# A change to a kernel

A Trainium2 kernel in raw Bass. Each change is traced through the code before it is run; then its result is given, and at the end why.

## The inputs

From the reference program:

~~~python
D_MODEL = 1024
BATCH = 1
SEQ = 512
DEPTH = 1
SSD_D_INNER = 1024
SSD_HEADDIM = 64
SSD_HEADS = SSD_D_INNER // SSD_HEADDIM
SSD_GROUPS = 2
SSD_HPG = SSD_HEADS // SSD_GROUPS
SSD_STATE = 128
CONV_WIDTH = 3
CHUNK = 128
SSD_CONV_DIM = SSD_D_INNER + 2 * SSD_GROUPS * SSD_STATE
MLA_HEADS = 16
QK_NOPE = 64
QK_ROPE = 32
V_HEAD = 64
Q_LORA = 384
KV_LORA = 256
Q_BLOCK = 128
ROPE_THETA = 10000.0
PEER_HEADS = 8
N_KEYS = 128
N_EXPERTS = N_KEYS * N_KEYS
KEY_HALF = 128
PEER_TOPK = 16
TOK_BLOCK = 128
EPS = 1e-6
IN_SIZES = (SSD_D_INNER, SSD_CONV_DIM, 2 * SSD_HEADS, Q_LORA, KV_LORA, QK_ROPE, 2 * D_MODEL)
IN_COLS = sum(IN_SIZES)
kernel_name = "hybrid_ssd_mla_peer_block"
_drawn_inputs = setup_inputs
def setup_inputs(seed: int = 0) -> dict:
    key = jax.random.key(seed)
    ks = jax.random.split(key, 32)
    f32 = jnp.float32
    nrm = lambda k, shape, scale: jax.random.normal(k, shape, f32) * scale
    gain = lambda k, n: 1.0 + 0.1 * jax.random.normal(k, (n,), f32)
    x = jax.random.normal(ks[0], (BATCH, SEQ, D_MODEL), f32)
    offsets = jax.random.randint(ks[1], (BATCH, 1), 0, 4096, dtype=jnp.int32)
    positions = offsets + jnp.arange(SEQ, dtype=jnp.int32)[None, :]
    dt_init_f = jnp.exp(jax.random.uniform(ks[6], (SSD_HEADS,), f32, math.log(1e-3), math.log(1e-1)))
    dt_init_b = jnp.exp(jax.random.uniform(ks[7], (SSD_HEADS,), f32, math.log(1e-3), math.log(1e-1)))
    inv_softplus = lambda t: t + jnp.log(-jnp.expm1(-t))
    return {
        "x": x,
        "positions": positions,
        "norm_mix_w": gain(ks[2], D_MODEL),
        "w_in": nrm(ks[3], (D_MODEL, IN_COLS), D_MODEL ** -0.5),
        "conv_w": nrm(ks[4], (CONV_WIDTH, SSD_CONV_DIM), CONV_WIDTH ** -0.5),
        "conv_b": nrm(ks[5], (SSD_CONV_DIM,), 0.02),
        "dt_bias_fwd": inv_softplus(dt_init_f),
        "dt_bias_bwd": inv_softplus(dt_init_b),
        "a_log_fwd": jnp.log(jax.random.uniform(ks[8], (SSD_HEADS,), f32, 1.0, 16.0)),
        "a_log_bwd": jnp.log(jax.random.uniform(ks[9], (SSD_HEADS,), f32, 1.0, 16.0)),
        "d_skip": gain(ks[10], SSD_HEADS),
        "ssd_norm_w": gain(ks[11], SSD_D_INNER),
        "q_a_norm_w": gain(ks[12], Q_LORA),
        "w_q_b": nrm(ks[13], (Q_LORA, MLA_HEADS * (QK_NOPE + QK_ROPE)), Q_LORA ** -0.5),
        "kv_a_norm_w": gain(ks[14], KV_LORA),
        "w_kv_b": nrm(ks[15], (KV_LORA, MLA_HEADS * (QK_NOPE + V_HEAD)), KV_LORA ** -0.5),
        "w_proj_ssd": nrm(ks[16], (SSD_D_INNER, D_MODEL), SSD_D_INNER ** -0.5),
        "w_proj_mla": nrm(ks[17], (MLA_HEADS * V_HEAD, D_MODEL), (MLA_HEADS * V_HEAD) ** -0.5),
        "w_out": nrm(ks[18], (D_MODEL, D_MODEL), D_MODEL ** -0.5),
        "norm_ffn_w": gain(ks[19], D_MODEL),
        "peer_w_q": nrm(ks[20], (D_MODEL, PEER_HEADS * 2 * KEY_HALF), D_MODEL ** -0.5),
        "peer_sub_keys": nrm(ks[21], (2, N_KEYS, KEY_HALF), KEY_HALF ** -0.5),
        "peer_u": nrm(ks[22], (N_EXPERTS, D_MODEL), D_MODEL ** -0.5),
        "peer_v": nrm(ks[23], (N_EXPERTS, D_MODEL), 0.5),
        "norm_final_w": gain(ks[24], D_MODEL),
    }
def setup_inputs(seed=0):
    import zlib
    import numpy as np
    out = dict(_drawn_inputs(seed))
    spreads = {}
    factors = {'q_a_norm_w': 3.229}
    for name, (base, spread) in spreads.items():
        noise = np.random.default_rng([zlib.crc32(name.encode()), seed]).standard_normal(out[name].shape)
        drawn = base * np.exp(spread * noise) if base else spread * noise
        out[name] = jnp.asarray(drawn.astype(out[name].dtype))
    for name, factor in factors.items():
        out[name] = (out[name] * factor).astype(out[name].dtype)
    return out
~~~

## The kernel

This version passes the check below. Parts that the changes do not touch are left out, as marked.

~~~python
import math
import numpy as np
import concourse.bass as bass
from concourse import mybir
F32 = mybir.dt.float32
F32R = mybir.dt.float32r
BF16 = mybir.dt.bfloat16
U32 = mybir.dt.uint32
I32 = mybir.dt.int32
ALU = mybir.AluOpType
ACT = mybir.ActivationFunctionType
AX_X = mybir.AxisListType.X
P = 128
EPS = 1e-6
CHUNK = 128
N_GROUPS = 2
HEADDIM = 64
QK_NOPE, QK_ROPE, V_HEAD = 64, 32, 64
QK = QK_NOPE + QK_ROPE
ROPE_THETA = 10000.0
# ... lines 21 to 26 stand in the diff
    def __init__(self, eng, sem):
        self.eng, self.sem, self.n, self.shift = eng, sem, 0, 0
    def did(self, ins):
        self.n += 1
        ins.then_inc(self.sem, 1)
        return self.n
    def wait(self, n=None):
        self.eng.wait_ge(self.sem, self.shift + (self.n if n is None else n))
# ... lines 35 to 47 stand in the diff
    D_INNER = ssd_norm_w.shape[0]
    HEADS = d_skip.shape[0]
    HPG = HEADS // N_GROUPS
    GD = D_INNER // N_GROUPS
    CONV_DIM = conv_b.shape[0]
    CT_N = CONV_DIM // P
    XS_CT = D_INNER // P
    Q_LORA, KV_LORA = q_a_norm_w.shape[0], kv_a_norm_w.shape[0]
    KQ, KKV = Q_LORA // P, KV_LORA // P
    A_HEADS = w_proj_mla.shape[0] // V_HEAD
# ... lines 58 to 61 left out
    P_HEADS = peer_w_q.shape[1] // (2 * P)
    N_I = peer_u.shape[0] // P
    SCALE = float(QK) ** -0.5
    assert S == 512 and D == 1024 and P_HEADS * TOPK == P and N_I == P and CHUNK == P
    def at(name, kb, shape, dt=F32):
        return nc.alloc_sbuf_tensor_at(name, shape, dt, offset=int((17 + kb) * KB))
    ident = at("ident", 0, [P, P])
# ... lines 69 to 71 left out
    iota = at("iota", 2, [P, P])
# ... lines 73 to 86 left out
    epsc = at("epsc", 10.75, [P, 4])
    rsum = at("rsum", 10.875, [P, 16])
    nmx = at("nmx", 10.9375, [P, 16])
    X = at("X", 12, [P, TT, D])
# ... lines 91 to 98 left out
    BT = at("BT", 140, [P, N_GROUPS, S])
# ... lines 100 to 127 left out
    QT = at("QT", 145, [P, 2, 2, S])
    KT = at("KT", 153, [P, 2, 2, S])
    Vt = at("Vt", 161, [P, 2, TT, 2, V_HEAD])
    Pr = at("Pr", 165, [P, 2, S])
    PT = at("PT", 169, [P, 2, TT, P])
    u2tok = at("u2tok", 108, [P, TT, D])
    rt = at("rt", 108, [P, 3, S])
    sc = at("sc", 124, [P, TT, 2 * P_HEADS, P])
    cur = at("cur", 156, [P, 2 * P_HEADS, P])
    pick = at("pick", 164, [P, 2 * P_HEADS, P])
    qT = at("qT", 172, [P, 2, S])
    cand = at("cand", 176, [P, P_HEADS, TOPK * TOPK])
    cand2 = at("cand2", 184, [P, P_HEADS, TOPK * TOPK])
    skraw = at("skraw", 192, [P, 2, P])
    skT = at("skT", 193, [P, 2, P])
    topv = at("topv", 194, [P, 2 * P_HEADS, TOPK])
    topi = at("topi", 195, [P, 2 * P_HEADS, TOPK], U32)
    topf = at("topf", 196, [P, 2 * P_HEADS, TOPK])
    best = at("best", 197, [P, P_HEADS, TOPK])
    bpos = at("bpos", 197.5, [P, P_HEADS, TOPK], U32)
    bab = at("bab", 198, [P, 2, P_HEADS, TOPK], U32)
# ... lines 149 to 174 stand in the diff
    def cols(w, lo, n):
        return w.rearrange("(k p) n -> p k n", p=P)[:, :, lo:lo + n]
    kvv = w_kv_b.rearrange("(k p) n -> p k n", p=P)
# ... lines 178 to 185 left out
    for j in range(2 * D // 256):
        chunks.append(("gate", j, cols(w_in, GATE0 + 256 * j, 256), KD, 256, "act"))
    for j in range(D // 256):
# ... lines 189 to 192 left out
    for j in range(D // 256):
        chunks.append(("pmla", j, cols(w_proj_mla, 256 * j, 256), KD, 256, "dve"))
    for j in range(D // 256):
# ... lines 196 to 198 left out
    NCH = len(chunks)
    first = {}
# ... lines 201 to 219 left out
    w_lo = sem("w_lo")
# ... lines 221 to 277 left out
    def act_turn(e, name, k, hi, col):
# ... lines 279 to 281 left out
        e.activation(hi, ps[:, ts_bank(n), :], ACT.Copy, scale=scale).then_inc(ts_hi, 1)
    def dve_turn(e, name, k, hi, lo, col):
# ... lines 284 to 286 left out
        e.scalar_tensor_tensor(out=lo, in0=ps[:, ts_bank(n), :], scalar=scale, in1=hi.bitcast(F32),
                               op0=ALU.mult, op1=ALU.subtract).then_inc(ts_lo, 1)
    def act_hi(e, c):
# ... lines 290 to 293 left out
        e.activation(part(wH, c), raw(c), ACT.Copy).then_inc(w_hi, 1)
    def dve_lo(e, c):
# ... lines 296 to 298 left out
        e.tensor_tensor(part(wL, c), raw(c), part(wH, c).bitcast(F32), ALU.subtract).then_inc(w_lo, 1)
    def pe_weights(e, c):
        e.wait_ge(w_lo, c + 1)
# ... lines 302 to 304 left out
    def product3(e, out_ap, pairs, first_mm=True, last_mm=True):
        n = 3 * len(pairs)
        i = 0
        for lh, ll, rh, rl in pairs:
            for a, b in ((lh, rh), (lh, rl), (ll, rh)):
                ins = e.matmul(out_ap, a, b, start=first_mm and i == 0, stop=last_mm and i == n - 1)
                i += 1
        return ins
    def pe_channels(e, c, hi, lo):
        pe_weights(e, c)
        wh, wl = part3(wH, c), part3(wL, c)
        for m in range(2):
            cs = slice(m * P, (m + 1) * P)
# ... lines 318 to 320 left out
    def pe_tokens(e, c, hi, lo):
# ... lines 322 to 324 left out
        for m in range(2):
            for h in range(2):
                ts = slice((2 * m + h) * P, (2 * m + h + 1) * P)
# ... lines 328 to 374 left out
    def over(ap, n):
        return ap.unsqueeze(2).broadcast_to([ap.shape[0], ap.shape[1], n])
# ... lines 377 to 388 left out
        for v, dst in ((dt_bias_fwd, dtb[:, 0:HEADS]), (dt_bias_bwd, dtb[:, HEADS:2 * HEADS]),
                       (a_log_fwd, aneg[:, 0:HEADS]), (a_log_bwd, aneg[:, HEADS:2 * HEADS]),
                       (d_skip, dsk[:]), (rope_inv, inv[:])):
# ... lines 392 to 436 left out
    def pe_front(e):
# ... lines 438 to 444 left out
        def turn_conv(ct):
            e.wait_ge(cact_done, ct + 1)
            wait_if(e, ct_out, ct - 1)
            src = cact[:, ct % 2, :] if ct < XS_CT else BT[:, ct - XS_CT, :]
# ... lines 449 to 475 left out
    def pe_ssd(e):
# ... lines 477 to 489 left out
        def rows(n):
            c, g, hf = n // 4, n // 2 % 2, n % 2
# ... lines 492 to 495 left out
            for d in range(2):
# ... lines 497 to 499 left out
                for h in range(4):
                    col = d * HEADS + g * HPG + hf * 4 + h
# ... lines 502 to 505 left out
        for n in range(4 * NSC):
            c, g, hf = n // 4, n // 2 % 2, n % 2
            tok = slice(c * P, (c + 1) * P)
# ... lines 509 to 679 left out
    def act_ssd(e):
        for n in range(4 * NSC):
# ... lines 682 to 684 left out
            for d in range(2):
                for h in range(4):
                    col = d * HEADS + g * HPG + hf * 4 + h
# ... lines 688 to 756 left out
    def dve_front(e, o):
# ... lines 758 to 779 left out
        o.did(e.scalar_tensor_tensor(out=trig[:, 3], in0=trig[:, 2], scalar=-1.0, in1=trig[:, 2], op0=ALU.mult, op1=ALU.max))
# ... lines 781 to 783 left out
        def conv_out(ct):
            e.wait_ge(ct_tr, ct + 1)
            dst = xtok[:, :, ct * P:(ct + 1) * P] if ct < XS_CT else Btok[:, :, (ct - XS_CT) * P:(ct - XS_CT + 1) * P]
            e.tensor_copy(dst, ps[:, 4 + ct % 2, :].rearrange("p (t n) -> p t n", t=TT)).then_inc(ct_out, 1)
        for c, (stage, j, *_) in enumerate(chunks[:first["pssd"]]):
# ... lines 789 to 846 left out
            if stage == "gate" and j == 2:
# ... lines 848 to 851 left out
                e.tensor_tensor(sdt[:, 5], ps[:, 6, 128:256].rearrange("p (t h) -> p t h", t=TT), sdt[:, 2],
                                ALU.subtract).then_inc(acs_out, 1)
# ... lines 854 to 863 left out
    def dve_ssd(e, o):
        e.wait_ge(gemm_done, 2 * first["pssd"])
        def fac(k, c, d):
            return over(sdt[:, k, c, d * HEADS:(d + 1) * HEADS], HD)
        for i in range(NSC - 1):
# ... lines 869 to 872 left out
            for d in range(2):
                c = i if d == 0 else NSC - 1 - i
                for g in range(N_GROUPS):
                    n = 4 * i + 2 * d + g
                    dst = prev[:, d, g, i, :]
                    if i == 0:
# ... lines 879 to 881 left out
                        e.tensor_copy(dst, ps[:, 6 + n % 2, :]).then_inc(st_out, 1)
# ... lines 883 to 887 left out
                    e.tensor_tensor(dst, ps[:, 6 + n % 2, :], dst, ALU.add).then_inc(st_out, 1)
        e.wait_ge(g_st[0], 16 * KD)
        e.wait_ge(g_st[1], 16 * KD)
        for n in range(4 * NSC):
            c, g, hf = n // 4, n // 2 % 2, n % 2
# ... lines 893 to 901 left out
            e.tensor_tensor(Mx[:, n % 2].rearrange("p d h n -> p (d h) n"), Lx[:, n % 2].rearrange("p d h n -> p (d h) n"),
                            CB[:, g, :].unsqueeze(1).broadcast_to([P, 8, P]), ALU.mult).then_inc(m_done, 1)
            if hf == 1:
# ... lines 905 to 913 left out
                o.wait()
# ... lines 915 to 940 left out
    def dve_attention(e, o):
# ... lines 942 to 945 left out
        o.wait()
        def rotate(u):
# ... lines 948 to 959 left out
            e.tensor_tensor(x1, rtmp[:, 0], rtmp[:, 1], ALU.subtract).then_inc(qrot_done, 1)
            e.tensor_tensor(x2, rtmp[:, 2], rtmp[:, 3], ALU.add).then_inc(qrot_done, 1)
# ... lines 962 to 975 left out
        def row_max(n):
            e.wait_ge(s_mm, n + 1)
            wait_if(e, e_done, n - 3)
            e.tensor_reduce(nmx[:, n % 4:n % 4 + 1], ps[:, 4 + n % 2, :], AX_X, ALU.max, negate=True).then_inc(mx_done, 1)
# ... lines 980 to 995 left out
    def dve_merge(e):
        for k in range(KD):
            dve_turn(e, "ym", k, actH[:, k, :], actL[:, k, :], None)
        for c in range(first["pmla"], first["out"]):
            if c > first["pmla"]:
                dve_lo(e, c + 1)
            for m in range(2):
# ... lines 1003 to 1007 left out
                e.tensor_tensor(mtmp[:, i % 2, :], mtmp[:, i % 2, :], mS[:, ct, :], ALU.add).then_inc(m_sum, 1)
                e.wait_ge(m_hi, ct + 1)
                e.tensor_tensor(mL[:, ct, :], mtmp[:, i % 2, :], mH[:, ct, :].bitcast(F32), ALU.subtract).then_inc(m_lo, 1)
        for c in range(first["out"], first["pq"]):
            dve_lo(e, c + 1)
            j = c - first["out"]
            for m in range(2):
                e.wait_ge(gemm_done, 2 * c + m + 1)
                dst = X[:, 2 * m:2 * m + 2, j * 256:(j + 1) * 256]
                e.tensor_tensor(dst, bank_tokens(c, m), dst, ALU.add).then_inc(out_dve, 1)
# ... lines 1018 to 1020 left out
    sc_mm = sem("sc_mm")
    sc_out = sem("sc_out")
    g_shift, g_exp = sem("g_shift"), sem("g_exp")
    r_done, r_tr, r_out = sem("r_done"), sem("r_tr"), sem("r_out")
    oh_done = sem("oh_done")
    gq_mm = sem("gq_mm")
# ... lines 1027 to 1033 stand in the diff
    t_hi = sem("t_hi")
    t_lo = sem("t_lo")
    h_mm = sem("h_mm")
    h_gelu = sem("h_gelu")
    w_mul = sem("w_mul")
    wt_hi = sem("wt_hi")
    wt_lo = sem("wt_lo")
    vt_hi = sem("vt_hi")
    vt_lo = sem("vt_lo")
    o_mm = sem("o_mm")
    o_add = sem("o_add")
    f_sq, f_rt, f_out, f_st = sem("f_sq"), sem("f_rt"), sem("f_out"), sem("f_st")
    NPQ = first["pq"]
    E_TILES = peer_u.shape[0] // P
    NITER = E_TILES // (2 * GRP)
    QPB = TB // 4
    def pe_routing(e):
# ... lines 1051 to 1054 left out
        for i in range(2):
            ins = e.transpose(ps[:, 6, i * P:(i + 1) * P], skraw[:, i, :], ident[:])
        ins.then_inc(sk_tr, 1)
        e.wait_ge(ts_lo, TS["u2"] + KD)
        def scores(c, m):
            s = 2 * (c - NPQ) + m
            e.wait_ge(out_act, taken[c][1] - 1 + m)
            wait_if(e, sc_out, s - 1)
# ... lines 1063 to 1067 left out
        for c in range(NPQ, NCH):
            pe_channels(e, c, actH[:], actL[:])
            if c > NPQ:
                scores(c - 1, 0)
# ... lines 1072 to 1083 stand in the diff
            wait_if(e, h_sq, t)
            if t == 0:
                e.wait_ge(ts_tr, TS["ym"] + KD)
            e.activation(u2tok[:, t, :], X[:, t, :], ACT.Square, accum_out=stat[:, t:t + 1]).then_inc(h_sq, 1)
        e.wait_ge(h_sq, TT)
        e.activation(stat[:, 4:8], stat[:, 0:4], ACT.Sqrt, bias=epsc[:, 0:1], scale=1.0 / D).then_inc(h_rt, 1)
        for k in range(KD):
            act_turn(e, "u2", k, actH[:, k, :], V_FFN)
        for c in range(NPQ, NCH):
            act_hi(e, c + 1)
            for m in range(2):
                e.wait_ge(gemm_done, 2 * c + m + 1)
# ... lines 1096 to 1104 stand in the diff
        for t in range(TT):
            e.tensor_scalar(u2tok[:, t, :], X[:, t, :], stat[:, 8 + t:9 + t], None, ALU.mult).then_inc(u2_tok, 1)
        for k in range(KD):
# ... lines 1108 to 1110 left out
        def scores_out(s):
            e.wait_ge(sc_mm, s + 1)
            e.tensor_copy(sc[:, :, s, :], ps[:, 4 + s % 2, :].rearrange("p (t n) -> p t n", t=TT)).then_inc(sc_out, 1)
        for c in range(NPQ, NCH):
            dve_lo(e, c + 1)
            if c > NPQ:
                scores_out(2 * (c - NPQ) - 2)
                scores_out(2 * (c - NPQ) - 1)
# ... lines 1119 to 1337 stand in the diff
            e.wait_ge(f_st, 16 * TT)
        @block.gpsimd
        def _(e):
# ... lines 1341 to 1352 stand in the diff
            pe_ssd(e)
            e.wait_ge(ys_tok, 2 * NSC)
            for k in range(KD):
                pe_turn(e, "ys", k, lambda t: ztok[:, t, k * P:(k + 1) * P])
            e.wait_ge(ts_lo, TS["ys"] + KD)
            for c in range(first["pssd"], first["q"]):
                pe_channels(e, c, actH[:], actL[:])
# ... lines 1360 to 1373 stand in the diff
            act_front(e, o)
            act_ssd(e)
            act_pssd(e)
# ... lines 1377 to 1388 stand in the diff
                e.wait_ge(f_sq, t + 1)
                e.activation(stat[:, 4 + t:5 + t], stat[:, t:t + 1], ACT.Sqrt, bias=epsc[:, 0:1], scale=1.0 / D
                             ).then_inc(f_rt, 1)
        @block.vector
        def _(e):
            o = Ordered(e, dvo)
            dve_front(e, o)
            dve_ssd(e, o)
            dve_pssd(e)
# ... lines 1398 to 1411 stand in the diff
                o.then(e.reciprocal(stat[:, 8 + t:9 + t], stat[:, 4 + t:5 + t]))
                e.scalar_tensor_tensor(out=ost[:, t, :], in0=X[:, t, :], scalar=stat[:, 8 + t:9 + t], in1=wfin[:],
                                       op0=ALU.mult, op1=ALU.mult).then_inc(f_out, 1)
_INS = ["x", "positions", "norm_mix_w", "w_in", "conv_w", "conv_b", "dt_bias_fwd", "dt_bias_bwd", "a_log_fwd",
        "a_log_bwd", "d_skip", "ssd_norm_w", "q_a_norm_w", "w_q_b", "kv_a_norm_w", "w_kv_b", "w_proj_ssd",
        "w_proj_mla", "w_out", "norm_ffn_w", "peer_w_q", "peer_sub_keys", "peer_u", "peer_v", "norm_final_w"]
def kernel(**inputs):
    import concourse.bacc as bacc
    from concourse.bass_utils import run_bass_kernel_spmd
    nc = bacc.Bacc("TRN2", target_bir_lowering=False, num_devices=1)
    arrays = {f"in_{n}": np.ascontiguousarray(inputs[n]) for n in _INS}
    exps = np.arange(0, QK_ROPE, 2, dtype=np.float32) / np.float32(QK_ROPE)
    arrays["in_rope_inv"] = (np.float32(1.0) / np.float32(ROPE_THETA) ** exps).astype(np.float32)
    args = [nc.dram_tensor(k, a.shape, mybir.dt.from_np(a.dtype), kind="ExternalInput").ap() for k, a in arrays.items()]
    shape = arrays["in_x"].shape
# ... lines 1427 to 1432 stand in the diff
~~~

## The check

Each version is built for the chip and then run in the instruction-level simulator with its race detector on. The run must end, and the outputs must be finite and agree with the reference within bounds. A version can fail by a data race, a semaphore race, a deadlock, NaN or inf, wrong values, a read of memory that it has not written, or a refusal by the build. The simulator fills memory that was never written with NaN and refuses most reads of bytes that still belong to an earlier tile. The race detector takes semaphore waits and drains, with what follows from them, as order. Queue order serves between TensorE's matmuls and transposes, except in the row-tile case below; on another engine it does not order a compute instruction's write after an earlier compute instruction's read, whatever the distance. It also counts as data races, when nothing orders them, two engines on one PSUM bank and 32-partition quadrant, reads included; two matmuls from different row tiles of one tiling mode into one bank and quadrant; and two Pool instructions in which different Q7 cores both read or both write the same 16 partitions, the cores being counted from each operand's start partition. A wait on an engine's compute instruction covers its earlier compute instructions. Most reads of SBUF or PSUM bytes last written under another tensor's name are refused, padding included.

## Change 1, to the kernel above

~~~diff
--- before.py
+++ after.py
@@ -21,6 +21,7 @@
 TOPK = 16
 NEG = -3.0e38
 MASKED = -1e30
+ROUTE_US = 46.0
 TWO_PI = 2.0 * math.pi
 KB = 1024
 class Ordered:
@@ -35,13 +36,18 @@
     def then(self, ins):
         self.did(ins)
         self.wait()
+    def again(self, turns, first, per):
+        self.shift = (turns - first) * per
+    def over(self, extra, per):
+        self.n += (extra - 1) * per
+        self.shift = 0
 def wait_if(eng, sem, value):
     if not isinstance(value, int) or value > 0:
         eng.wait_ge(sem, value)
 def block_kernel(nc, x, positions, norm_mix_w, w_in, conv_w, conv_b, dt_bias_fwd, dt_bias_bwd,
                  a_log_fwd, a_log_bwd, d_skip, ssd_norm_w, q_a_norm_w, w_q_b, kv_a_norm_w, w_kv_b,
                  w_proj_ssd, w_proj_mla, w_out, norm_ffn_w, peer_w_q, peer_sub_keys, peer_u, peer_v,
-                 norm_final_w, rope_inv, out, gates_dram, G_dram):
+                 norm_final_w, rope_inv, out, gates_dram, G_dram, act_dram):
     _, S, D = x.shape
     TT = S // P
     KD = D // P
@@ -149,26 +155,30 @@
     babf = at("babf", 199, [P, 2, P_HEADS, TOPK])
     gate = at("gate", 200, [P, 2, P_HEADS, TOPK])
     gsum = at("gsum", 201, [P, 2, P_HEADS])
-    R3 = at("R3", 201.25, [P, 2, 3, P_HEADS * TOPK])
+    R3 = at("R3", 201.25, [P, 3, P_HEADS * TOPK])
+    scur = at("scur", 114, [P, 2 * P_HEADS, P])
+    ghi = at("ghi", 122, [P, S], F32R)
+    glo = at("glo", 202.75, [P, S], F32R)
     TB = 32
     NTB = S // TB
-    Gst = at("Gst", 60, [P, 2, N_I, TB])
-    oneI = at("oneI", 92, [P, 2, 4, P])
-    oneJ = at("oneJ", 96, [P, 2, 4, P])
+    Gst = at("Gst", 124, [P, 2, N_I, TB])
+    oneI = at("oneI", 156, [P, 2, 2, 4, P], F32R)
+    oneJ = at("oneJ", 164, [P, 2, 4, P], F32R)
     GRP = 4
     Uraw = at("Uraw", 60, [P, 4, D])
-    Vraw = at("Vraw", 76, [P, 4, D])
-    UTh = at("UTh", 92, [P, 2, KD, P], F32R)
-    UTl = at("UTl", 100, [P, 2, KD, P], F32R)
-    Vh = at("Vh", 108, [P, 5, D], F32R)
-    Vl = at("Vl", 128, [P, 5, D], F32R)
-    Wh = at("Wh", 148, [P, 5, S], F32R)
-    Wl = at("Wl", 158, [P, 5, S], F32R)
-    ga = at("ga", 168, [P, 2, S])
-    Wf = at("Wf", 172, [P, 2, S])
-    Gt = at("Gt", 176, [P, 2, NTB, GRP, TB])
+    UTh = at("UTh", 76, [P, 2, KD, P], F32R)
+    UTl = at("UTl", 84, [P, 2, KD, P], F32R)
+    ga = at("ga", 92, [P, 4, S])
+    Vh = [at("Vh0", 100, [P, GRP, D], F32R), at("Vh1", 28, [P, GRP, D], F32R)]
+    Vl = [at("Vl0", 116, [P, GRP, D], F32R), at("Vl1", 44, [P, GRP, D], F32R)]
+    Wh = [at("Wh0", 132, [P, GRP, S], F32R), at("Wh1", 60, [P, GRP, S], F32R)]
+    Wl = [at("Wl0", 140, [P, GRP, S], F32R), at("Wl1", 68, [P, GRP, S], F32R)]
+    Vraw = at("Vraw", 148, [P, 4, D])
+    hid = at("hid", 164, [P, 4, S])
+    Gt = at("Gt", 172, [P, 2, NTB, GRP, TB])
+    Wf = at("Wf", 188, [P, 2, S])
     wfin = at("wfin", 192, [P, D])
-    ost = at("ost", 60, [P, TT, D])
+    ost = at("ost", 76, [P, TT, D])
     def sem(name):
         return nc.alloc_semaphore(name)
     ps = nc.alloc_psum_tensor("ps", [P, 8, 512], F32)
@@ -1027,7 +1037,9 @@
     gq_out = sem("gq_out")
     gb_st = [sem(f"gb_st{s}") for s in range(2)]
     u_in = [sem(f"u_in{s}") for s in range(4)]
+    ga_st = [sem(f"ga_st{s}") for s in range(4)]
     v_in = [sem(f"v_in{s}") for s in range(4)]
+    hid_in = [sem(f"hid_in{s}") for s in range(4)]
     gt_in = [sem(f"gt_in{s}") for s in range(2)]
     wf_in = sem("wf_in")
     t_mm = sem("t_mm")
@@ -1072,12 +1084,6 @@
                 scores(c - 1, 1)
         scores(NCH - 1, 0)
         scores(NCH - 1, 1)
-        for t in range(TT):
-            e.wait_ge(r_done, 3 * (t + 1))
-            wait_if(e, r_out, t)
-            for r in range(3):
-                ins = e.transpose(ps[:, 6, r * P:(r + 1) * P], R3[:, t % 2, r, :], ident[:])
-            ins.then_inc(r_tr, 1)
     def act_routing(e):
         for t in range(TT):
             e.wait_ge(out_dve, taken[NPQ - 1][1])
@@ -1096,9 +1102,6 @@
                 if c > NPQ:
                     e.wait_ge(sc_mm, 2 * (c - NPQ) + m - 1)
                 e.activation(qT[:, m, :], bank(c, m), ACT.Copy).then_inc(out_act, 1)
-        for t in range(TT):
-            e.wait_ge(g_shift, t + 1)
-            e.activation(gate[:, 1], gate[:, 0], ACT.Exp).then_inc(g_exp, 1)
     def dve_routing(e, o):
         e.wait_ge(h_rt, 1)
         o.then(e.reciprocal(stat[:, 8:12], stat[:, 4:8]))
@@ -1119,219 +1122,242 @@
         scores_out(2 * P_HEADS - 2)
         scores_out(2 * P_HEADS - 1)
         e.wait_ge(sc_out, 2 * P_HEADS)
-        def top16(n, src, rest, vals, idx):
+    def route(e, o, t):
+        def ready():
+            o.wait()
+            e.tensor_copy(epsc[:, 2:3], epsc[:, 1:2])
+        def top16(n, src, rest, vals, idx, cost):
             for s in range(n):
                 o.did(e.max(vals(s, 0), src(s)))
-            o.wait()
+                yield cost
+            ready()
             for s in range(n):
                 o.did(e.max_index(idx(s, 0), vals(s, 0), src(s)))
+                yield cost
                 o.did(e.match_replace(rest(s), vals(s, 0), src(s), NEG))
-            o.wait()
+                yield cost
+            ready()
             for s in range(n):
                 o.did(e.max(vals(s, 8), rest(s)))
-            o.wait()
+                yield cost
+            ready()
             for s in range(n):
                 o.did(e.max_index(idx(s, 8), vals(s, 8), rest(s)))
-            o.wait()
+                yield cost
+            ready()
         H8 = P_HEADS
-        for t in range(TT):
-            top16(2 * H8, lambda s: sc[:, t, s, :], lambda s: cur[:, s, :],
-                  lambda s, k: topv[:, s, k:k + 8], lambda s, k: topi[:, s, k:k + 8])
-            o.did(e.tensor_copy(topf[:], topi[:]))
-            tv = topv[:].rearrange("p (h i) k -> p h i k", i=2)
-            tf = topf[:].rearrange("p (h i) k -> p h i k", i=2)
-            grid = [P, H8, TOPK, TOPK]
-            o.then(e.tensor_tensor(cand[:].rearrange("p h (a b) -> p h a b", a=TOPK),
-                                   tv[:, :, 0, :].unsqueeze(3).broadcast_to(grid),
-                                   tv[:, :, 1, :].unsqueeze(2).broadcast_to(grid), ALU.add))
-            top16(H8, lambda s: cand[:, s, :], lambda s: cand2[:, s, :],
-                  lambda s, k: best[:, s, k:k + 8], lambda s, k: bpos[:, s, k:k + 8])
-            e.tensor_tensor(gate[:, 0], best[:], best[:, :, 0:1].broadcast_to([P, H8, TOPK]), ALU.subtract
-                            ).then_inc(g_shift, 1)
-            o.did(e.tensor_scalar(bab[:, 0], bpos[:], 4, None, ALU.logical_shift_right))
-            o.then(e.tensor_scalar(bab[:, 1], bpos[:], TOPK - 1, None, ALU.bitwise_and))
-            o.then(e.tensor_copy(babf[:], bab[:]))
-            k16 = iota[:, 0:TOPK].unsqueeze(1).unsqueeze(1).broadcast_to(grid)
-            picks = (cur, pick)
-            if t >= 2:
-                e.wait_ge(r_tr, t - 1)
-            for i in range(2):
-                eq = picks[i][:].rearrange("p s (r k) -> p (s r) k", k=TOPK).rearrange("p (h r) k -> p h r k", h=H8)
-                o.then(e.tensor_tensor(eq, babf[:, i].unsqueeze(3).broadcast_to(grid), k16, ALU.is_equal))
-                o.then(e.tensor_tensor(eq, eq, tf[:, :, i, :].unsqueeze(2).broadcast_to(grid), ALU.mult))
-                e.tensor_reduce(R3[:, t % 2, i, :].rearrange("p (h r) -> p h r", h=H8), eq, AX_X, ALU.add).then_inc(r_done, 1)
-            e.wait_ge(g_exp, t + 1)
-            o.then(e.tensor_reduce(gsum[:, 0], gate[:, 1], AX_X, ALU.add))
-            o.then(e.reciprocal(gsum[:, 1], gsum[:, 0]))
-            e.tensor_tensor(R3[:, t % 2, 2, :].rearrange("p (h r) -> p h r", h=H8), gate[:, 1],
-                            gsum[:, 1].unsqueeze(2).broadcast_to([P, H8, TOPK]), ALU.mult).then_inc(r_done, 1)
-            e.wait_ge(r_done, 3 * (t + 1))
-            e.wait_ge(r_tr, t + 1)
-            e.tensor_copy(rt[:, :, t * P:(t + 1) * P], ps[:, 6, 0:3 * P].rearrange("p (r n) -> p r n", r=3)
-                          ).then_inc(r_out, 1)
-    def dve_onehots(e, b2):
-        for q in range(2 * QPB):
-            n = b2 * 2 * QPB + q
-            wait_if(e, gq_mm, n - 1)
-            for r in range(4):
-                tok = n * 4 + r
-                col = [rt[:, k, bass.ds(tok, 1)] for k in range(3)]
-                e.tensor_scalar(oneI[:, q % 2, r, :], iota[:], col[0], col[2], ALU.is_equal, ALU.mult)
-                ins = e.tensor_scalar(oneJ[:, q % 2, r, :], iota[:], col[1], None, ALU.is_equal)
-            ins.then_inc(oh_done, 1)
-    def pe_gates(e, b2):
-        for q in range(2 * QPB):
-            n = b2 * 2 * QPB + q
-            e.wait_ge(oh_done, n + 1)
-            wait_if(e, gq_out, n - 3)
-            for r in range(4):
-                ins = e.matmul(ps[:, q % 4, r * P:(r + 1) * P], oneJ[:, q % 2, r, :], oneI[:, q % 2, r, :],
-                               start=True, stop=True)
-            ins.then_inc(gq_mm, 1)
-    def act_gates(e, b2):
-        for q in range(2 * QPB):
-            n = b2 * 2 * QPB + q
-            s, qq = q // QPB, q % QPB
-            if qq == 0:
-                wait_if(e, gb_st[s], 16 * b2)
-            e.wait_ge(gq_mm, n + 1)
-            e.activation(Gst[:, s, :, 4 * qq:4 * qq + 4].rearrange("p i t -> p t i"),
-                         ps[:, q % 4, :].rearrange("p (t i) -> p t i", t=4), ACT.Copy).then_inc(gq_out, 1)
-    def sp_gates(e, b2):
+        o.then(e.tensor_copy(scur[:], sc[:, bass.ds(t, 1)].rearrange("p a s n -> p (a s) n")))
+        yield 1.2
+        yield from top16(2 * H8, lambda s: scur[:, s, :], lambda s: cur[:, s, :],
+                         lambda s, k: topv[:, s, k:k + 8], lambda s, k: topi[:, s, k:k + 8], 0.2)
+        o.did(e.tensor_copy(topf[:], topi[:]))
+        yield 0.3
+        tv = topv[:].rearrange("p (h i) k -> p h i k", i=2)
+        tf = topf[:].rearrange("p (h i) k -> p h i k", i=2)
+        grid = [P, H8, TOPK, TOPK]
+        o.then(e.tensor_tensor(cand[:].rearrange("p h (a b) -> p h a b", a=TOPK),
+                               tv[:, :, 0, :].unsqueeze(3).broadcast_to(grid),
+                               tv[:, :, 1, :].unsqueeze(2).broadcast_to(grid), ALU.add))
+        yield 2.2
+        yield from top16(H8, lambda s: cand[:, s, :], lambda s: cand2[:, s, :],
+                         lambda s, k: best[:, s, k:k + 8], lambda s, k: bpos[:, s, k:k + 8], 0.33)
+        e.tensor_tensor(gate[:, 0], best[:], best[:, :, 0:1].broadcast_to([P, H8, TOPK]), ALU.subtract
+                        ).then_inc(g_shift, 1)
+        o.did(e.tensor_scalar(bab[:, 0], bpos[:], 4, None, ALU.logical_shift_right))
+        o.then(e.tensor_scalar(bab[:, 1], bpos[:], TOPK - 1, None, ALU.bitwise_and))
+        o.then(e.tensor_copy(babf[:], bab[:]))
+        yield 0.8
+        k16 = iota[:, 0:TOPK].unsqueeze(1).unsqueeze(1).broadcast_to(grid)
+        wait_if(e, r_tr, t)
+        for i in range(2):
+            eq = (cur, pick)[i][:].rearrange("p s (r k) -> p (s r) k", k=TOPK).rearrange("p (h r) k -> p h r k", h=H8)
+            o.then(e.tensor_tensor(eq, babf[:, i].unsqueeze(3).broadcast_to(grid), k16, ALU.is_equal))
+            yield 2.2
+            o.then(e.tensor_tensor(eq, eq, tf[:, :, i, :].unsqueeze(2).broadcast_to(grid), ALU.mult))
+            yield 2.2
+            e.tensor_reduce(R3[:, i, :].rearrange("p (h r) -> p h r", h=H8), eq, AX_X, ALU.add).then_inc(r_done, 1)
+            yield 2.2
+        e.wait_ge(g_exp, t + 1)
+        o.then(e.tensor_reduce(gsum[:, 0], gate[:, 1], AX_X, ALU.add))
+        o.then(e.reciprocal(gsum[:, 1], gsum[:, 0]))
+        e.tensor_tensor(R3[:, 2, :].rearrange("p (h r) -> p h r", h=H8), gate[:, 1],
+                        gsum[:, 1].unsqueeze(2).broadcast_to([P, H8, TOPK]), ALU.mult).then_inc(r_done, 1)
+        yield 0.6
+    def pe_route(e, t):
+        e.wait_ge(r_done, 3 * t + 3)
+        wait_if(e, r_out, t)
+        for r in range(3):
+            ins = e.transpose(ps[:, 6, r * P:(r + 1) * P], R3[:, r, :], ident[:])
+        ins.then_inc(r_tr, 1)
+    def act_route(e, t):
+        e.wait_ge(g_shift, t + 1)
+        e.activation(gate[:, 1], gate[:, 0], ACT.Exp).then_inc(g_exp, 1)
+    def dve_route_out(e, t):
+        e.wait_ge(r_tr, t + 1)
+        e.tensor_copy(rt[:, :, bass.ds(t * P, P)], ps[:, 6, 0:3 * P].rearrange("p (r n) -> p r n", r=3)
+                      ).then_inc(r_out, 1)
+    def dve_onehots(e, b2, q):
+        n = b2 * 2 * QPB + q
+        wait_if(e, gq_mm, n - 1)
+        for r in range(4):
+            tok = bass.ds(n * 4 + r, 1)
+            e.tensor_scalar(oneI[:, q % 2, 0, r, :], iota[:], rt[:, 0, tok], ghi[:, tok].bitcast(F32),
+                            ALU.is_equal, ALU.mult)
+            e.tensor_scalar(oneI[:, q % 2, 1, r, :], iota[:], rt[:, 0, tok], glo[:, tok].bitcast(F32),
+                            ALU.is_equal, ALU.mult)
+            ins = e.tensor_scalar(oneJ[:, q % 2, r, :], iota[:], rt[:, 1, tok], None, ALU.is_equal)
+        ins.then_inc(oh_done, 1)
+    def pe_gates(e, b2, q):
+        n = b2 * 2 * QPB + q
+        e.wait_ge(oh_done, n + 1)
+        wait_if(e, gq_out, n - 1)
+        for r in range(4):
+            for k in range(2):
+                ins = e.matmul(ps[:, 6 + q % 2, r * P:(r + 1) * P], oneJ[:, q % 2, r, :], oneI[:, q % 2, k, r, :],
+                               start=k == 0, stop=k == 1)
+        ins.then_inc(gq_mm, 1)
+    def act_gates(e, b2, q):
+        n = b2 * 2 * QPB + q
+        s, qq = q // QPB, q % QPB
+        if qq == 0:
+            wait_if(e, gb_st[s], 16 * b2)
+        e.wait_ge(gq_mm, n + 1)
+        e.activation(Gst[:, s, :, 4 * qq:4 * qq + 4].rearrange("p i t -> p t i"),
+                     ps[:, 6 + q % 2, :].rearrange("p (t i) -> p t i", t=4), ACT.Copy).then_inc(gq_out, 1)
+    def pool_gates(e, b2):
         for s in range(2):
             e.wait_ge(gq_out, b2 * 2 * QPB + (s + 1) * QPB)
             e.dma_start(G_dram[bass.ds(b2 * 2 + s, 1)].rearrange("b j i t -> j (b i t)"),
                         Gst[:, s].rearrange("p i t -> p (i t)")).then_inc(gb_st[s], 16)
-    def vw_slot(x):
-        return x // GRP % 2 if x % GRP == 0 else x % GRP + 1
-    def vw_free(e, E, x):
-        if x % GRP == 0:
-            wait_if(e, o_mm, 2 * E - 8)
-        else:
-            wait_if(e, o_mm, 2 * (E - x % GRP))
-    def sp_experts(e, it):
-        for x in range(8):
-            E = it * 8 + x
-            wait_if(e, t_mm, 2 * E - 6)
-            e.dma_start(Uraw[:, x % 4, :], peer_u[bass.ds(E * P, P), :]).then_inc(u_in[x % 4], 16)
-    def pool_experts(e, it):
-        for x in range(8):
-            E = it * 8 + x
-            if x % GRP == 0:
-                wait_if(e, w_mul, E - GRP)
-                e.dma_start(Gt[:, x // GRP].rearrange("p b i t -> p b (i t)"),
-                            G_dram[:, :, bass.ds(E, GRP), :].rearrange("b j i t -> j b (i t)")).then_inc(gt_in[x // GRP], 16)
-            wait_if(e, vt_lo, E - 3)
-            e.dma_start(Vraw[:, x % 4, :], peer_v[bass.ds(E * P, P), :]).then_inc(v_in[x % 4], 16)
-    def landed(e, sems, E, x):
-        n = len(sems)
-        it, xx = (E - x % 8) * (16 // n), x % 8
-        e.wait_ge(sems[xx % n], it + 16 * (xx // n + 1))
+    def in_slot(e, sems, E, x):
+        e.wait_ge(sems[x], 4 * E + 16 - 4 * x)
     def pe_turn_u(e, E, x):
-        landed(e, u_in, E, x)
+        in_slot(e, u_in, E, x)
         wait_if(e, t_lo, 2 * E - 2)
         for hf in range(2):
             for k in range(4):
                 ins = e.transpose(ps[:, 2 + 2 * (x % 2) + hf, k * P:(k + 1) * P],
-                                  Uraw[:, x % 4, (4 * hf + k) * P:(4 * hf + k + 1) * P], ident[:])
+                                  Uraw[:, x, (4 * hf + k) * P:(4 * hf + k + 1) * P], ident[:])
             ins.then_inc(t_mm, 1)
-    def pe_hidden(e, E, x):
+    def pe_hidden(e, E, x, turn=True):
         e.wait_ge(t_lo, 2 * E + 2)
         wait_if(e, h_gelu, E - 1)
         product3(e, ps[:, x % 2, :], [(UTh[:, x % 2, k, :], UTl[:, x % 2, k, :], actH[:, k, :], actL[:, k, :])
                                       for k in range(KD)]).then_inc(h_mm, 1)
-    def pe_outputs(e, E, x):
-        e.wait_ge(wt_lo, E)
-        e.wait_ge(vt_lo, E)
-        sl = [vw_slot((x - GRP + k) % 8) for k in range(GRP)]
-        for b in range(2 * TT):
-            t, hf = b // 2, b % 2
-            wait_if(e, o_add, 2 * E - 8 + b - 1)
-            ts, cs = slice(t * P, (t + 1) * P), slice(hf * 512, (hf + 1) * 512)
-            product3(e, ps[:, 6 + b % 2, :], [(Wh[:, s, ts], Wl[:, s, ts], Vh[:, s, cs], Vl[:, s, cs]) for s in sl]
-                     ).then_inc(o_mm, 1)
-    def pe_step(e, E, x, last=False):
-        pe_hidden(e, E, x)
-        if not (last and x % 8 >= 6):
-            pe_turn_u(e, E + 2, (x + 2) % 8)
-        if x % GRP == 0 and not (isinstance(E, int) and E == 0):
-            pe_outputs(e, E, x % 8)
+        if turn:
+            pe_turn_u(e, E + 2, (x + 2) % 4)
     def act_turn_u(e, E, x):
         wait_if(e, h_mm, E - 1)
         for hf in range(2):
             e.wait_ge(t_mm, 2 * E + hf + 1)
             e.activation(UTh[:, x % 2, 4 * hf:4 * hf + 4, :], ps[:, 2 + 2 * (x % 2) + hf, :].rearrange("p (k n) -> p k n", k=4),
                          ACT.Copy).then_inc(t_hi, 1)
-    def act_step(e, E, x, last=False):
-        x8 = x % 8
+    def act_hidden(e, E, x, turn=True):
         e.wait_ge(h_mm, E + 1)
-        wait_if(e, w_mul, E - 1)
-        e.activation(ga[:, x % 2, :], ps[:, x % 2, :], ACT.Gelu).then_inc(h_gelu, 1)
-        if not (last and x8 >= 6):
-            act_turn_u(e, E + 2, (x + 2) % 8)
-        vw_free(e, E, x8)
-        e.wait_ge(w_mul, E + 1)
-        e.activation(Wh[:, vw_slot(x8), :], Wf[:, x % 2, :], ACT.Copy).then_inc(wt_hi, 1)
-        landed(e, v_in, E, x)
-        e.activation(Vh[:, vw_slot(x8), :], Vraw[:, x % 4, :], ACT.Copy).then_inc(vt_hi, 1)
+        if not (isinstance(E, int) and E < 4):
+            e.wait_ge(ga_st[x], 4 * E - 4 * x)
+        e.activation(ga[:, x, :], ps[:, x % 2, :], ACT.Gelu).then_inc(h_gelu, 1)
+        if turn:
+            act_turn_u(e, E + 2, (x + 2) % 4)
     def dve_turn_u(e, E, x):
         for hf in range(2):
             e.wait_ge(t_hi, 2 * E + hf + 1)
             e.tensor_tensor(UTl[:, x % 2, 4 * hf:4 * hf + 4, :],
                             ps[:, 2 + 2 * (x % 2) + hf, :].rearrange("p (k n) -> p k n", k=4),
                             UTh[:, x % 2, 4 * hf:4 * hf + 4, :].bitcast(F32), ALU.subtract).then_inc(t_lo, 1)
-    def dve_add_outputs(e, E):
+    def dve_hidden(e, E, x, turn=True):
+        if turn:
+            dve_turn_u(e, E + 2, (x + 2) % 4)
+    def sp_load_u(e, E, x):
+        e.dma_start(Uraw[:, x, :], peer_u[bass.ds(E * P, P), :]).then_inc(u_in[x], 16)
+    def sp_hidden(e, E, x, load=True):
+        e.wait_ge(h_gelu, E + 1)
+        e.dma_start(act_dram[bass.ds(E, 1)].rearrange("a j t -> j (a t)"), ga[:, x, :]).then_inc(ga_st[x], 16)
+        if load:
+            e.wait_ge(t_mm, 2 * E + 6)
+            sp_load_u(e, E + 6, (x + 2) % 4)
+    R_TILES, L_TILES, G_TILES = 12, 4, 8
+    R_END = TT * R_TILES
+    G0 = R_END + L_TILES
+    G_END = G0 + (NTB // 2) * G_TILES
+    assert G_END + 2 <= E_TILES and R_TILES % 4 == L_TILES % 4 == G_TILES % 4 == 0
+    def sp_second(e, E, x):
+        g = x // GRP
+        if x % GRP == 0:
+            wait_if(e, w_mul, E - GRP)
+            e.dma_start(Gt[:, g].rearrange("p b i t -> p b (i t)"),
+                        G_dram[:, :, bass.ds(E, GRP), :].rearrange("b j i t -> j b (i t)")).then_inc(gt_in[g], 16)
+        wait_if(e, w_mul, E - 3)
+        e.dma_start(hid[:, x % 4, :], act_dram[bass.ds(E, 1)].rearrange("a j t -> j (a t)")).then_inc(hid_in[x % 4], 16)
+    def pool_second(e, E, x):
+        wait_if(e, vt_lo, E - 3)
+        e.dma_start(Vraw[:, x % 4, :], peer_v[bass.ds(E * P, P), :]).then_inc(v_in[x % 4], 16)
+    def act_second(e, E, x):
+        g, k = x // GRP, x % GRP
+        in_slot(e, v_in, E, x % 4)
+        wait_if(e, o_mm, 2 * (E - k) - 8)
+        e.activation(Vh[g][:, k, :], Vraw[:, x % 4, :], ACT.Copy).then_inc(vt_hi, 1)
+        e.wait_ge(w_mul, E + 1)
+        e.activation(Wh[g][:, k, :], Wf[:, x % 2, :], ACT.Copy).then_inc(wt_hi, 1)
+    def dve_second(e, E, x):
+        g, k = x // GRP, x % GRP
+        if k == 0:
+            e.wait_ge(gt_in[g], 2 * (E - x) + 16)
+        in_slot(e, hid_in, E, x % 4)
+        wait_if(e, wt_lo, E - 1)
+        e.tensor_tensor(Wf[:, x % 2, :].rearrange("p (b t) -> p b t", b=NTB),
+                        hid[:, x % 4, :].rearrange("p (b t) -> p b t", b=NTB), Gt[:, g, :, k, :], ALU.mult
+                        ).then_inc(w_mul, 1)
+        e.wait_ge(vt_hi, E + 1)
+        e.tensor_tensor(Vl[g][:, k, :], Vraw[:, x % 4, :], Vh[g][:, k, :].bitcast(F32), ALU.subtract
+                        ).then_inc(vt_lo, 1)
+        e.wait_ge(wt_hi, E + 1)
+        e.tensor_tensor(Wl[g][:, k, :], Wf[:, x % 2, :], Wh[g][:, k, :].bitcast(F32), ALU.subtract
+                        ).then_inc(wt_lo, 1)
+        for b in (2 * k - 2, 2 * k - 1):
+            dve_add_output(e, 2 * (E - k) - 8 + b, b % 8)
+    def dve_add_output(e, n, b):
+        if isinstance(n, int) and n < 0:
+            return
+        t, hf = b // 2, b % 2
+        e.wait_ge(o_mm, n + 1)
+        dst = X[:, t, hf * 512:(hf + 1) * 512]
+        e.tensor_tensor(dst, ps[:, b, :], dst, ALU.add).then_inc(o_add, 1)
+    def pe_second(e, E, g):
+        e.wait_ge(wt_lo, E + GRP)
+        e.wait_ge(vt_lo, E + GRP)
         for b in range(2 * TT):
             t, hf = b // 2, b % 2
-            e.wait_ge(o_mm, 2 * E - 8 + b + 1)
-            dst = X[:, t, hf * 512:(hf + 1) * 512]
-            e.tensor_tensor(dst, ps[:, 6 + b % 2, :], dst, ALU.add).then_inc(o_add, 1)
-    def dve_step(e, E, x, last=False):
-        x8 = x % 8
-        if x8 % GRP == 0:
-            landed(e, gt_in_by_tile, E, x)
-        e.wait_ge(h_gelu, E + 1)
-        wait_if(e, wt_lo, E - 1)
-        e.tensor_tensor(Wf[:, x % 2, :].rearrange("p (b t) -> p b t", b=NTB), ga[:, x % 2, :].rearrange("p (b t) -> p b t", b=NTB),
-                        Gt[:, x8 // GRP, :, x8 % GRP, :], ALU.mult).then_inc(w_mul, 1)
-        if not (last and x8 >= 6):
-            dve_turn_u(e, E + 2, (x + 2) % 8)
-        e.wait_ge(wt_hi, E + 1)
-        e.tensor_tensor(Wl[:, vw_slot(x8), :], Wf[:, x % 2, :], Wh[:, vw_slot(x8), :].bitcast(F32), ALU.subtract
-                        ).then_inc(wt_lo, 1)
-        e.wait_ge(vt_hi, E + 1)
-        e.tensor_tensor(Vl[:, vw_slot(x8), :], Vraw[:, x % 4, :], Vh[:, vw_slot(x8), :].bitcast(F32), ALU.subtract
-                        ).then_inc(vt_lo, 1)
-        if x8 % GRP == 0 and not (isinstance(E, int) and E == 0):
-            dve_add_outputs(e, E)
-    class _ByTile:
-        def __len__(self):
-            return 8
-        def __getitem__(self, x):
-            return gt_in[x // GRP]
-    gt_in_by_tile = _ByTile()
-    def steps(e, step):
-        step(e, 0, 0)
-        step(e, 1, 1)
-        for x in range(2, 10):
+            wait_if(e, o_add, 2 * E + b - 7)
+            ts, cs = slice(t * P, (t + 1) * P), slice(hf * 512, (hf + 1) * 512)
+            product3(e, ps[:, b, :], [(Wh[g][:, k, ts], Wl[g][:, k, ts], Vh[g][:, k, cs], Vl[g][:, k, cs])
+                                      for k in range(GRP)]).then_inc(o_mm, 1)
+    def two_groups(e, step):
+        for x in range(8):
             step(e, x, x)
-        with e.Fori(1, NITER - 1) as it:
-            for x in range(2, 10):
+        with e.Fori(1, NITER) as it:
+            for x in range(8):
                 step(e, it * 8 + x, x)
-        for x in range(2, 8):
-            step(e, (NITER - 1) * 8 + x, x, last=True)
     with nc.Block() as block:
         @block.sync
         def _(e):
             sp_front(e)
-            sp_gates(e, 0)
-            with e.Fori(1, NTB // 2) as b2:
-                sp_gates(e, b2)
+            e.wait_ge(w_lo, NCH)
+            for E in range(4):
+                sp_load_u(e, E, E)
+            e.wait_ge(t_mm, 4)
+            sp_load_u(e, 4, 0)
+            sp_load_u(e, 5, 1)
+            with e.Fori(0, (E_TILES - 8) // 4) as i:
+                for x in range(4):
+                    sp_hidden(e, i * 4 + x, x)
+            for E in range(E_TILES - 8, E_TILES):
+                sp_hidden(e, E, E % 4, load=E + 6 < E_TILES)
+            for x in range(4):
+                e.wait_ge(ga_st[x], 4 * E_TILES)
             e.wait_ge(gb_st[0], 16 * NTB // 2)
             e.wait_ge(gb_st[1], 16 * NTB // 2)
-            sp_experts(e, 0)
-            with e.Fori(1, NITER) as it:
-                sp_experts(e, it)
+            two_groups(e, sp_second)
             for t in range(TT):
                 e.wait_ge(f_out, t + 1)
                 e.dma_start(out[0, t * P:(t + 1) * P, :], ost[:, t, :]).then_inc(f_st, 16)
@@ -1341,12 +1367,13 @@
             pool_front(e)
             e.wait_ge(v_done, NU)
             e.dma_start(skraw[:], peer_sub_keys.rearrange("i n d -> n i d")).then_inc(sk_in, 16)
+            pool_gates(e, 0)
+            with e.Fori(1, NTB // 2) as b2:
+                pool_gates(e, b2)
             e.wait_ge(gb_st[0], 16 * NTB // 2)
             e.wait_ge(gb_st[1], 16 * NTB // 2)
             e.dma_start(wfin[:], norm_final_w.rearrange("(a n) -> a n", a=1).broadcast_to([P, D])).then_inc(wf_in, 16)
-            pool_experts(e, 0)
-            with e.Fori(1, NITER) as it:
-                pool_experts(e, it)
+            two_groups(e, pool_second)
         @block.tensor
         def _(e):
             pe_front(e)
@@ -1360,14 +1387,32 @@
             pe_attention(e)
             pe_merge(e)
             pe_routing(e)
-            pe_gates(e, 0)
-            with e.Fori(1, NTB // 2) as b2:
-                pe_gates(e, b2)
-            e.wait_ge(gq_out, S // 4)
+            e.wait_ge(sc_out, 2 * P_HEADS)
             pe_turn_u(e, 0, 0)
             pe_turn_u(e, 1, 1)
-            steps(e, pe_step)
-            pe_outputs(e, E_TILES, 0)
+            for x in range(R_TILES):
+                pe_hidden(e, x, x % 4)
+            with e.Fori(1, TT) as t:
+                for x in range(R_TILES):
+                    pe_hidden(e, t * R_TILES + x, x % 4)
+                    if x == 1:
+                        pe_route(e, t - 1)
+            for E in range(R_END, G0):
+                pe_hidden(e, E, E % 4)
+                if E == R_END + 1:
+                    pe_route(e, TT - 1)
+            def beside_gates(b2):
+                for x in range(G_TILES):
+                    pe_hidden(e, b2 * G_TILES + G0 + x, x % 4)
+                    pe_gates(e, b2, 2 * x)
+                    pe_gates(e, b2, 2 * x + 1)
+            beside_gates(0)
+            with e.Fori(1, NTB // 2) as b2:
+                beside_gates(b2)
+            for E in range(G_END, E_TILES):
+                pe_hidden(e, E, E % 4, turn=E + 2 < E_TILES)
+            e.wait_ge(h_gelu, E_TILES)
+            two_groups(e, lambda e, E, x: pe_second(e, E, x // GRP) if x % GRP == 0 else None)
         @block.scalar
         def _(e):
             o = Ordered(e, aco)
@@ -1377,12 +1422,30 @@
             act_attention(e)
             act_merge(e)
             act_routing(e)
-            act_gates(e, 0)
-            with e.Fori(1, NTB // 2) as b2:
-                act_gates(e, b2)
             act_turn_u(e, 0, 0)
             act_turn_u(e, 1, 1)
-            steps(e, act_step)
+            def beside_routing(t):
+                for x in range(R_TILES):
+                    act_hidden(e, t * R_TILES + x, x % 4)
+                    if x == R_TILES - 2:
+                        act_route(e, t)
+            beside_routing(0)
+            with e.Fori(1, TT) as t:
+                beside_routing(t)
+            for E in range(R_END, G0):
+                act_hidden(e, E, E % 4)
+            def beside_gates(b2):
+                for x in range(G_TILES):
+                    act_hidden(e, b2 * G_TILES + G0 + x, x % 4)
+                    act_gates(e, b2, 2 * x)
+                    act_gates(e, b2, 2 * x + 1)
+            beside_gates(0)
+            with e.Fori(1, NTB // 2) as b2:
+                beside_gates(b2)
+            for E in range(G_END, E_TILES):
+                act_hidden(e, E, E % 4, turn=E + 2 < E_TILES)
+            two_groups(e, act_second)
+            e.wait_ge(o_mm, 2 * E_TILES)
             for t in range(TT):
                 e.wait_ge(o_add, 2 * E_TILES - 8 + 2 * (t + 1))
                 e.activation(ost[:, t, :], X[:, t, :], ACT.Square, accum_out=stat[:, t:t + 1]).then_inc(f_sq, 1)
@@ -1398,14 +1461,45 @@
             dve_attention(e, o)
             dve_merge(e)
             dve_routing(e, o)
-            e.wait_ge(r_out, TT)
-            dve_onehots(e, 0)
-            with e.Fori(1, NTB // 2) as b2:
-                dve_onehots(e, b2)
             dve_turn_u(e, 0, 0)
             dve_turn_u(e, 1, 1)
-            steps(e, dve_step)
-            dve_add_outputs(e, E_TILES)
+            def beside_routing(t):
+                pieces = route(e, o, t)
+                for x in range(R_TILES):
+                    dve_hidden(e, t * R_TILES + x, x % 4)
+                    if x == 2 and not (isinstance(t, int) and t == 0):
+                        dve_route_out(e, t - 1)
+                    spent = 0.0
+                    for cost in pieces:
+                        spent += cost
+                        if spent > ROUTE_US / R_TILES and x < R_TILES - 1:
+                            break
+            o_before = o.n
+            beside_routing(0)
+            per = o.n - o_before
+            with e.Fori(1, TT) as t:
+                o.again(t, 1, per)
+                beside_routing(t)
+            o.over(TT - 1, per)
+            for E in range(R_END, G0):
+                dve_hidden(e, E, E % 4)
+            dve_route_out(e, TT - 1)
+            e.wait_ge(r_out, TT)
+            o.then(e.tensor_copy(ghi[:], rt[:, 2, :]))
+            o.then(e.tensor_tensor(glo[:], rt[:, 2, :], ghi[:].bitcast(F32), ALU.subtract))
+            def beside_gates(b2):
+                for x in range(G_TILES):
+                    dve_onehots(e, b2, 2 * x)
+                    dve_hidden(e, b2 * G_TILES + G0 + x, x % 4)
+                    dve_onehots(e, b2, 2 * x + 1)
+            beside_gates(0)
+            with e.Fori(1, NTB // 2) as b2:
+                beside_gates(b2)
+            for E in range(G_END, E_TILES):
+                dve_hidden(e, E, E % 4, turn=E + 2 < E_TILES)
+            two_groups(e, dve_second)
+            for n in range(2 * E_TILES - 10, 2 * E_TILES):
+                dve_add_output(e, n, n % 8)
             e.wait_ge(wf_in, 16)
             for t in range(TT):
                 e.wait_ge(f_rt, t + 1)
@@ -1427,6 +1521,7 @@
     out = nc.dram_tensor("out_0", shape, F32, kind="ExternalOutput").ap()
     gates_dram = nc.dram_tensor("gates_dram", (2 * shape[2] // P, P, shape[1]), F32, kind="Internal").ap()
     G_dram = nc.dram_tensor("G_dram", (shape[1] // 32, P, P, 32), F32, kind="Internal").ap()
-    block_kernel(nc, *args, out, gates_dram, G_dram)
+    act_dram = nc.dram_tensor("act_dram", (arrays["in_peer_u"].shape[0] // P, P, shape[1]), F32, kind="Internal").ap()
+    block_kernel(nc, *args, out, gates_dram, G_dram, act_dram)
     r = run_bass_kernel_spmd(nc, [arrays], core_ids=[0])
     return r.results[0]["out_0"]
~~~

### Trace

1. Hunks in order.
   - Constants and class: `ROUTE_US`, `again` and `over` on `Ordered`, and an `act_dram` argument.
   - Buffers: single `R3`; new `scur`, `ghi`, `glo`, `hid`; moved `Gst`, `oneI`, `oneJ`, `UTh`, `UTl`, `ga`, `Vh`, `Vl`, `Wh`, `Wl`, `Vraw`, `Gt`, `Wf`, `ost`.
   - Semaphores: `ga_st[4]`, `hid_in[4]`.
   - Routing: static blocks leave `pe_routing`, `act_routing` and `dve_routing`; `route` becomes a generator, with a copy inside epsc.
   - Gates: hi/lo one-hots, banks 6 and 7, stores issued from Pool.
   - Experts: pass one (transpose, hidden, gelu, store to `act_dram`) runs beside routing and gates; pass two does multiply, split and output product on banks 0..7.
   - Engine blocks are rewired to match.

2. Space, in KiB. Pass one: `Uraw` 60-76, `UTh` 76-84, `UTl` 84-92, `ga` 92-100, `rt` 108-114, `scur` 114-122, `ghi` 122-124, `sc` or `Gst` 124-156, `cur` or `oneI` 156-164, `pick` 164-172 or `oneJ` 164-168. `R3` ends at 202.75. `glo` ends at 204.75, which with the base is 221.75 of 224. In bytes, 17*1024 + 204.75*1024 = 227,072 against 229,376. It fits. No simultaneously live pair overlaps here.

3. Does `Ordered` keep count through `Fori(1, TT)`? Route 0 raises n by per. The loop body is traced once, so n rises by per again, with waits at `(t-1)*per + n`. Trip t=1 has shift 0, t=3 has 2*per. Afterwards `over(3, per)` adds 2*per, giving 4*per for four real executions, and sets shift to 0. Correct. A `break` leaves the generator alive because `pieces` holds it, and x=11 drains it.

4. Where does DVE wait for `g_exp`? The budget per tile is 46/12 = 3.83.
   - x=0 spends 1.2 + 14*0.2. x=1..3 take 20 pieces each, leaving 6 of 80.
   - x=4 takes those 6, 0.3, 2.2 and one piece of 0.33. x=5..7 take 12 each, reaching 37 of 40.
   - x=8 takes 3 pieces, `g_shift`, 0.8 and the first is_equal. x=9 takes multiply and reduce. x=10 takes is_equal and multiply.
   - x=11 takes the last reduce, then `e.wait_ge(g_exp, t + 1)`.

   ACT does `act_route` after tile x=10, needing `g_shift` from DVE step 8. PE tile 10 needs `t_lo` from DVE step 8 as well. DVE's x=11 turn needs ACT past its x=10. No cycle.

5. PE transposes t-1 at x==1, after `r_done >= 3t`, all issued by DVE's previous x=11. `dve_route_out(t-1)` at x==2 waits `r_tr >= t`. DVE's turn at x=2 needs ACT tile 12t+2, hence PE past its route, which needs only past events. At t=1 the wait on `r_out` is for 0. The single `R3` is rewritten after `wait_if(e, r_tr, t)`, which closes its reuse. `gate[:, 0]` is rewritten after `g_exp >= t` was met, and `gate[:, 1]` after a later `g_shift`, whose wait covers DVE's earlier reads.

6. The added `e.tensor_copy(epsc[:, 2:3], epsc[:, 1:2])` reads column 1. The initialisation of epsc is left out, so whether column 1 was written cannot be closed from the printed lines. Column 2 is not read in them. Repeated writes of column 2 are separated by `o.wait()` on later instructions. The other route reads follow `ready()`, `then`, or the waits on `sc_out` and `g_exp`. The Trainium skill's VectorE page says queue order does not make a same-engine read-after-write safe; here each such read has a semaphore wait.

7. Pass one slots. `u_in[x] >= 4E+16-4x` gives 16, 32, 48 for E=x, x+4, x+8. SP loads E+6 after `t_mm >= 2E+6`, meaning tile E+2 was transposed, the former user of slot (x+2)%4. The loop covers E=0..119, the tail 120..127, and loads end at 127. `ga_st[x] >= 4E-4x` is 16 at E=4+x: the store of E-4 landed. Bank x%2 waits `h_gelu >= E-1`; banks 2..5 wait `t_lo >= 2E-2`; `UTh` waits `h_mm >= E-1`. Each names tile E-2.

8. Tile counts: 48 beside routing, 48..51 between, 8*8 = 64 giving 52..115, then 116..127. All bases are multiples of 4, so slots agree. The first `Uraw` load waits only `e.wait_ge(w_lo, NCH)`. What lies at 60-76 just before is left out; if raw weight chunks, that wait covers both readers. `UTh` and `ga` are first written after PE's own later work.

9. Gates: n = 16*b2+q. `oneI` slot q%2 waits `gq_mm >= n-1`, bank 6+q%2 waits `gq_out >= n-1`; both name n-2. DVE's one-hots 2x and 2x+1 need gates through 2x-1 at most, which PE issued at tile x-1, so no cycle. Could `start=k == 0` for r=1 hurt r=0? The PSUM page in the Trainium skill says it clears bits over the bank, not data; r=0 is already complete. `ghi` plus `glo` restores the gate, and `o.then` orders both. Operands are F32R pairs, with pointer scalars viewed as F32. Bank 6's last routing read precedes `oh_done` through `r_out >= TT`.

10. `Gst` reuse waits `gb_st[s] >= 16*b2`; totals are 16*8 = 128, the value awaited. Pool has one store in flight per semaphore: the next follows ACT's wait on it.

11. Handover to pass two. SP waits `ga_st[x] >= 512` = 32*16, so `act_dram` is complete. Pool waits both `gb_st` before filling `Vraw` over `Gst` and `oneI`. ACT has passed `h_mm >= 128` before writing `Vh1` at 28, so a hidden product cannot be reading what that range held. DVE writes `Vl` only after `vt_hi`, which follows `v_in` and so all gates, covering `scur` and `ghi` reads.

12. Pass two counters. `hid` waits `w_mul >= E-3`, `Gt` waits `w_mul >= E-4`, and `gt_in[g]` is awaited at 16*it+16. `Vh`/`Wh` wait `o_mm >= 2*E0-8`: the group two back is finished. PE bank b waits `o_add >= 2E+b-7`, the previous group's add: 1 at E=4, b=0. DVE adds at k=0 have n=2*E0-10 and 2*E0-9, banks 6 and 7. For E0=4 those are -2 and -1, skipped. The tail 246..255 runs banks 6, 7, then 0..7. Successive adds into one X half are ordered through PE's `o_add` wait.

13. Could pass two deadlock? DVE at E0, k=0 needs `Vh` of E0, hence group E0-8 complete. That group's writes need the adds of E0-12, the last two made at k=0 of E0-4. They are earlier in the stream. DVE at k=1 needs group E0-4, whose splits are done and whose bank waits on E0-8 end with the adds at k=0. It closes.

14. End: ACT waits `o_mm >= 256` and `o_add >= 250+2t`, exactly the adds through half 2t+1. `ost` at 76-92 covers only idle `UTh`/`UTl`.

15. No fault is established. The riskiest new access is `Vh1` over 28-44, closed by ACT's `e.wait_ge(h_mm, E + 1)` at E=127. Left unseen are epsc column 1 and the old contents of 60-76. The forecast is that the version passes.

Verdict before the run: it passes the check (chance of passing: 80 in 100).

### Result

The version passed the check.

## Why change 1 passed

A near version failed with a data race:

~~~text
PsumBankConflict: PSUM bank conflict (core 0): DVE READ(ps) and the earlier PE WRITE(ps) both use PSUM bank 4, partitions 0-31, and nothing orders them: the earlier instruction is PE instruction #4593 and engine DVE is only synchronized with PE instructions through #4578.
Prior Instruction I-6056 :  PE Matmult out=[dt.float32@ps_set+2304:[[4096, 128], [1, 128]]] in=[dt.float32@ident_49_set:[[128, 128], [1, 128]], dt.float32@Uraw_140_set+1280:[[4096, 128], [1, 128]]] start_tensor_calc=True stop_tensor_calc=True is_transpose=True tile_size=(128, 128) tile_position=(0, 0) 
[cut]
~~~

From that version to this one:

~~~diff
--- before.py
+++ after.py
@@ -1124,9 +1124,12 @@
         e.wait_ge(sc_out, 2 * P_HEADS)
     def route(e, o, t):
+        def ready():
+            o.wait()
+            e.tensor_copy(epsc[:, 2:3], epsc[:, 1:2])
         def top16(n, src, rest, vals, idx, cost):
             for s in range(n):
                 o.did(e.max(vals(s, 0), src(s)))
                 yield cost
-            o.wait()
+            ready()
             for s in range(n):
                 o.did(e.max_index(idx(s, 0), vals(s, 0), src(s)))
@@ -1134,13 +1137,13 @@
                 o.did(e.match_replace(rest(s), vals(s, 0), src(s), NEG))
                 yield cost
-            o.wait()
+            ready()
             for s in range(n):
                 o.did(e.max(vals(s, 8), rest(s)))
                 yield cost
-            o.wait()
+            ready()
             for s in range(n):
                 o.did(e.max_index(idx(s, 8), vals(s, 8), rest(s)))
                 yield cost
-            o.wait()
+            ready()
         H8 = P_HEADS
         o.then(e.tensor_copy(scur[:], sc[:, bass.ds(t, 1)].rearrange("p a s n -> p (a s) n")))
@@ -1385,4 +1388,5 @@
             pe_merge(e)
             pe_routing(e)
+            e.wait_ge(sc_out, 2 * P_HEADS)
             pe_turn_u(e, 0, 0)
             pe_turn_u(e, 1, 1)
~~~

The weakest place is the first use of banks 4 and 5 by the U transposes. `scores_out(s)` reads `ps[:, 4 + s % 2, :]`, while `pe_turn_u(e, 1, 1)` writes banks 4 and 5. Its own guard, `wait_if(e, t_lo, 2 * E - 2)`, has value 0 at E=1 and emits no wait. The kernel before the change was protected because PE first waited `r_done`, which DVE raises after its score copies. The change removes that block from `pe_routing` and starts the transposes early. `e.wait_ge(sc_out, 2 * P_HEADS)` on PE restores the order: all 16 copies finish first. It cannot deadlock, since PE has already issued all score matmuls.

The near version lacks that wait. Its message names a PE transpose at `ps_set+2304` from `Uraw_140_set+1280`: bank 4, slot 1, hf=0, k=2. The DVE read is likely `scores_out(14)`, which waits only for `sc_mm` 15. The distance fits: if #4578 ends score 14, four matmuls for score 15, eight transposes of tile 0 and three of tile 1 reach #4593.

The deciding rule, two engines on one bank and quadrant with nothing ordering them, is in the message and in the skill's PSUM page, which reports a hardware error for such collisions. The near version was not run on a chip.

The trace in hindsight. The forecast was right, but no step decided this risk. Step 7 covers banks 2..5 with "`t_lo >= 2E-2`"; the values at E=0 and 1 are -2 and 0, so that guard is absent, and the earlier readers of banks 4 and 5 were never examined. The added `sc_out` wait is not mentioned, and step 15 ranks `Vh1` instead. Steps 6 and 8 leave open epsc column 1 and the old contents of 60-76; step 8's `UTh`/`ga` remark and step 11's remark on the range at 28 also lean on unseen lines. The pass settles these doubts for the simulator only.

To carry over. When a change removes a block whose waits stood before a PSUM bank's next user, trace the first write by the new user, where `wait_if` emits nothing, back to the bank's last reader on another engine.
